# A change to a kernel

A Trainium2 kernel in raw Bass. Each change is traced through the code before it is run; then its result is given, and at the end why.

## The inputs

From the reference program:

~~~python
D_MODEL = 1024
BATCH = 1
SEQ = 256
DEPTH = 2
N_MIXERS = 2
ATTN_Q_HEADS = 16
ATTN_KV_HEADS = 2
ATTN_HEAD_DIM = 64
WINDOW = 128
ATTN_BLOCK = 128
RET_HEADS = 4
RET_QK_DIM = D_MODEL // RET_HEADS
RET_V_DIM = 2 * D_MODEL // RET_HEADS
RET_CHUNK = 128
ROPE_BASE = 10000.0
FFN_DIM = 2816
DEEPNORM_ALPHA = (2.0 * DEPTH) ** 0.25
DEEPNORM_BETA = (8.0 * DEPTH) ** -0.25
LN_EPS = 1e-5
GN_EPS = 1e-6
NEG_INF = -1e30
N_ATTN_LAYERS = (DEPTH + 1) // 2
N_RET_LAYERS = DEPTH // 2
ATTN_QKV_DIM = (ATTN_Q_HEADS + 2 * ATTN_KV_HEADS) * ATTN_HEAD_DIM
RET_PROJ_DIM = 2 * RET_HEADS * RET_QK_DIM + 2 * RET_HEADS * RET_V_DIM
kernel_name = "hybrid_swa_sink_retention_macaron_deepnorm"
_drawn_inputs = setup_inputs
def setup_inputs(seed: int = 0) -> dict:
    key = jax.random.key(seed)
    ks = jax.random.split(key, 14)
    f32 = jnp.float32
    D, F = D_MODEL, FFN_DIM
    nrm = lambda k, shape, s: jax.random.normal(k, shape, f32) * s
    return {
        "x": nrm(ks[0], (BATCH, SEQ, D), 1.0),
        "ln_g": 1.0 + nrm(ks[1], (DEPTH, 3, D), 0.02),
        "ln_b": nrm(ks[2], (DEPTH, 3, D), 0.02),
        "ffn1_w_gate_up": nrm(ks[3], (DEPTH, D, 2 * F), D ** -0.5),
        "ffn1_w_down": nrm(ks[4], (DEPTH, F, D), F ** -0.5 * DEEPNORM_BETA),
        "ffn2_w_gate_up": nrm(ks[5], (DEPTH, D, 2 * F), D ** -0.5),
        "ffn2_w_down": nrm(ks[6], (DEPTH, F, D), F ** -0.5 * DEEPNORM_BETA),
        "attn_w_qkv": nrm(ks[7], (N_ATTN_LAYERS, D, ATTN_QKV_DIM), D ** -0.5),
        "attn_b_qkv": nrm(ks[8], (N_ATTN_LAYERS, ATTN_QKV_DIM), 0.02),
        "attn_sinks": nrm(ks[9], (N_ATTN_LAYERS, ATTN_Q_HEADS), 1.0),
        "attn_w_o": nrm(ks[10], (N_ATTN_LAYERS, ATTN_Q_HEADS * ATTN_HEAD_DIM, D),
                        (ATTN_Q_HEADS * ATTN_HEAD_DIM) ** -0.5 * DEEPNORM_BETA),
        "attn_b_o": nrm(ks[11], (N_ATTN_LAYERS, D), 0.02),
        "ret_w_qkvg": nrm(ks[12], (N_RET_LAYERS, D, RET_PROJ_DIM), D ** -0.5),
        "ret_w_o": nrm(ks[13], (N_RET_LAYERS, RET_HEADS * RET_V_DIM, D),
                       (RET_HEADS * RET_V_DIM) ** -0.5 * DEEPNORM_BETA),
    }
def setup_inputs(seed=0):
    import zlib
    import numpy as np
    out = dict(_drawn_inputs(seed))
    spreads = {}
    factors = {'attn_b_qkv': 7.742, 'attn_sinks': 5.93, 'attn_b_o': 3.71}
    for name, (base, spread) in spreads.items():
        noise = np.random.default_rng([zlib.crc32(name.encode()), seed]).standard_normal(out[name].shape)
        drawn = base * np.exp(spread * noise) if base else spread * noise
        out[name] = __import__('jax').numpy.asarray(drawn.astype(out[name].dtype))
    for name, factor in factors.items():
        out[name] = (out[name] * factor).astype(out[name].dtype)
    return out
~~~

## The kernel

This version passes the check below. Parts that the changes do not touch are left out, as marked.

~~~python
import concourse.bass as bass
from concourse import mybir
from contextlib import ExitStack
P = 128
D = 1024
SEQ = 256
NT = SEQ // P
KD = D // P
FFN = 2816
HC = 256
NCH = FFN // HC
KF = FFN // P
NH, NKV, DH = 16, 2, 64
NB = NH // 2
RH, RQ, RV = 4, 256, 512
SLOT = 2048
RING = 4
BANK = 512
ALPHA = (2.0 * 2) ** 0.25
LN_EPS, GN_EPS = 1e-5, 1e-6
FFN_SLOTS = 2 * NCH + KF // 2
ATT_SLOTS = 1 + 4 + 4
RET_SLOTS = 24 + 8
FFN_BASE = [0, FFN_SLOTS + ATT_SLOTS, 2 * FFN_SLOTS + ATT_SLOTS, 3 * FFN_SLOTS + ATT_SLOTS + RET_SLOTS]
ATT_BASE = FFN_SLOTS
RET_BASE = 3 * FFN_SLOTS + ATT_SLOTS
N_SLOTS = 4 * FFN_SLOTS + ATT_SLOTS + RET_SLOTS
FFN_NORM = [0, 2, 3, 5]
ATT_NORM, RET_NORM = 1, 4
N_NORMS = 6
END_SLOT = [FFN_SLOTS, ATT_BASE + ATT_SLOTS, FFN_BASE[1] + FFN_SLOTS, FFN_BASE[2] + FFN_SLOTS,
            RET_BASE + RET_SLOTS, N_SLOTS]
def trunk(nc, x, weights, norm_rows, norm_cols, att_cols, sinks, att_rows, ident_in, mask_in, rope_in, decay_in, out):
    f32 = mybir.dt.float32
    f32r = mybir.dt.float32r
    ALU = mybir.AluOpType
    ACT = mybir.ActivationFunctionType
    AX = mybir.AxisListType
    ctx = ExitStack()
    with ctx:
        def sb(name, shape, dt=f32, within=ctx):
            return within.enter_context(nc.sbuf_tensor(name, shape, dt))
        def sem(name):
            return ctx.enter_context(nc.semaphore(name))
        w_raw = sb("w_raw", [P, RING, SLOT])
        w_hi = sb("w_hi", [P, RING, SLOT], f32r)
        w_lo = sb("w_lo", [P, RING, SLOT], f32r)
        xT_hi = sb("xT_hi", [P, KD, SEQ], f32r)
        xT_lo = sb("xT_lo", [P, KD, SEQ], f32r)
        x_nat = sb("x_nat", [P, NT, D])
        z = sb("z", [P, NT, D])
        xT_full = sb("xT_full", [P, KD, P])
        gain_row = sb("gain_row", [P, D])
        bias_row = sb("bias_row", [P, D])
        cols = sb("cols", [P, 2, N_NORMS, KD])
        stats = sb("stats", [P, NT, 2, 6])
        moments = sb("moments", [P, NT, 2])
        rstd = sb("rstd", [P, NT, 1])
        eps_pow = sb("eps_pow", [P, 3])
        ident = sb("ident", [P, P])
        gn_stats = sb("gn_stats", [P, NT, 6])
        gn_moments = sb("gn_moments", [P, NT, 2])
        gn_rstd = sb("gn_rstd", [P, NT, 1])
        def ffn_tensors(f):
            with ExitStack() as r:
                return [sb(f"{n}{f}", s, d, r) for n, s, d in (
                    ("hT_hi", [P, KF, SEQ], f32r), ("hT_lo", [P, KF, SEQ], f32r),
                    ("silu_gate", [P, NT, HC], f32), ("h_nat", [P, NT, HC], f32))]
        ffn_bufs = [ffn_tensors(f) for f in range(4)]
        with ExitStack() as r:
            oT_hi = sb("oT_hi", [P, NB, SEQ], f32r, r)
            oT_lo = sb("oT_lo", [P, NB, SEQ], f32r, r)
            q_nat = sb("q_nat", [P, NT, BANK], f32, r)
            qT = sb("qT", [P, NB, SEQ], f32, r)
            k_twice = sb("k_twice", [P, NT, NKV, 2, DH], f32, r)
# ... lines 76 to 92 left out
        with ExitStack() as r:
# ... lines 94 to 99 left out
            with ExitStack() as early:
                rqkT = sb("rqkT", [P, 16, SEQ], f32, early)
                by_cos = sb("by_cos", [P, BANK], f32, early)
                by_sin = sb("by_sin", [P, BANK], f32, early)
                rot = sb("rot", [P, NT, BANK], f32, early)
            gT_hi = sb("gT_hi", [P, 16, SEQ], f32r, r)
            gT_lo = sb("gT_lo", [P, 16, SEQ], f32r, r)
        ps = [ctx.enter_context(nc.psum_tensor(f"bank{b}", [P, BANK], f32)) for b in range(8)]
        O = [[ps[7], ps[6]], [ps[1], ps[0]]]
        Y = [[ps[4 + 2 * t + n] for n in range(2)] for t in range(NT)]
# ... lines 110 to 115 left out
        cols_loaded = sem("cols_loaded")
        rows_loaded = sem("rows_loaded")
        att_consts = sem("att_consts")
        ret_consts = sem("ret_consts")
        hi_ready = sem("hi_ready")
        lo_ready = sem("lo_ready")
        slots_used = sem("slots_used")
        y_ready = sem("y_ready")
        sums_ready = sem("sums_ready")
        stats_ready = sem("stats_ready")
        var_ready = sem("var_ready")
        rstd_ready = sem("rstd_ready")
        xhat_ready = sem("xhat_ready")
        xT_psum = sem("xT_psum")
        xT_a_full = sem("xT_a_full")
        xT_a_hi = sem("xT_a_hi")
        xT_b_full = sem("xT_b_full")
        xT_b_hi = sem("xT_b_hi")
        xT_ready = sem("xT_ready")
        x_scaled = sem("x_scaled")
        xnat_ready = sem("xnat_ready")
        res_ready = sem("res_ready")
        eps_ready = sem("eps_ready")
        silu_ready = sem("silu_ready")
        h_ready = sem("h_ready")
# ... lines 141 to 183 left out
        def used(s):
            return s + 1
        block = ctx.enter_context(nc.Block())
        @block.sync
        def _(sp):
            def load(s, i=0):
                if s >= RING:
                    sp.wait_ge(lo_ready, s - RING + 1 + RING * i)
                sp.dma_start(w_raw[:, s % RING, :], weights[bass.ds((s + RING * i) * P, P), :]).then_inc(raw_loaded[s % RING], 16)
            for k in range(4):
                at = slice(k * BANK, (k + 1) * BANK)
                sp.dma_start(w_raw[:, 0, at], weights[0:P, at]).then_inc(first_raw[k] if k < 3 else raw_loaded[0], 16)
            for s in range(1, RING):
                load(s)
            sp.dma_start(cols[:], norm_cols).then_inc(cols_loaded, 16)
            with sp.Fori(0, N_SLOTS // RING - 1) as i:
                for s in range(RING, 2 * RING):
# ... lines 201 to 203 left out
            for t in range(NT):
                for n in range(2):
                    sp.wait_ge(out_ready, 2 * t + n + 1)
                    sp.dma_start(out[t * P:(t + 1) * P, n * BANK:(n + 1) * BANK],
                                 z[:, t, n * BANK:(n + 1) * BANK]).then_inc(out_stored, 16)
            sp.wait_ge(out_stored, 16 * 2 * NT)
        @block.tensor
        def _(pe):
            def three(bank, hi, lo, whi, wlo, start, stop):
                nc.tensor.matmul(bank, hi, whi, start=start, stop=False)
                nc.tensor.matmul(bank, hi, wlo, start=False, stop=False)
                return nc.tensor.matmul(bank, lo, whi, start=False, stop=stop)
            def part(s, t, width, act_hi, act_lo, k, at, banks, start, stop, halves=None):
                tok = slice(t * P, (t + 1) * P)
                for n in halves or range(len(banks)):
                    w = slice(at * width + n * BANK, at * width + min(width, (n + 1) * BANK))
                    done = three(banks[n][:, 0:min(width, BANK)], act_hi[:, k, tok], act_lo[:, k, tok],
                                 w_hi[:, s % RING, w], w_lo[:, s % RING, w], start, stop)
                return done
            def wait_slot(s, i=0):
                pe.wait_ge(lo_ready, s + 1 + RING * i)
            def x_transposes(number, t, src):
                for half in range(2):
                    if number >= NT:
                        pe.wait_ge(xhat_ready, 2 * (number - NT) + half + 1)
                    for k in range(4):
                        f = slice((4 * half + k) * P, (4 * half + k + 1) * P)
                        done = nc.tensor.transpose(ps[2 * half + t][:, k * P:(k + 1) * P], src[:, t, f], ident[:])
                    done.then_inc(xT_psum, 1)
            def norm_number(norm, t):
                return NT * (norm + 1) + t
            def opening(base, spec, norm):
                for t in range(NT):
                    number = norm_number(norm, t)
                    for j, (width, banks, parts) in enumerate(spec):
                        if t == 0 and j == 2:
                            if norm < 0:
                                pe.wait_ge(x_loaded[1], 16)
                            x_transposes(norm_number(norm, 1), 1, x_nat if norm < 0 else z)
                        if t == 0 and base + j > 0:
                            wait_slot(base + j)
                        for k0, first, last in parts:
                            if (j, k0) in ((0, 0), (0, 4), (1, 4)):
                                pe.wait_ge(xT_ready, 2 * number + 1 + k0 // 4)
                            for k in range(4):
                                if t == 0 and base + j == 0:
                                    pe.wait_ge(*((first_lo, k + 1) if k < 3 else (lo_ready, 1)))
                                done = part(base + j, t, width, xT_hi, xT_lo, k0 + k, k0 + k - parts[0][0], [banks[t]],
                                            first and k == 0, last and k == 3)
                        if t == 1:
                            done.then_inc(slots_used, 1)
            def closing(base, act_hi, act_lo, k0, norm, parted=None):
                for t in range(NT):
                    if parted:
                        pe.wait_ge(oT_ready, parted + t + 1)
                    for n in range(2):
                        for j in range(2):
                            if t == 0 and n == 0:
# ... lines 262 to 264 left out
                            for k in range(2):
                                done = part(base + j, t, D, act_hi, act_lo, k0 + 2 * j + k, k, Y[t], False,
                                            j == 1 and k == 1, halves=(n,))
                            if t == 1 and n == 1:
                                done.then_inc(slots_used, 1)
                        if (t, n) != (1, 1):
                            done.then_inc(y_ready, 1)
            def output_slot(s, act_hi, act_lo, k0, first, between=None):
                wait_slot(s)
                for t in range(NT):
                    if t and between:
                        between()
                    for k in range(2):
                        done = part(s, t, D, act_hi, act_lo, k0 + k, k, Y[t], first and k == 0, False)
                done.then_inc(slots_used, 1)
            def half_chunk(s, half, banks, i=0, between=None):
                wait_slot(s, i)
                for t in range(NT):
                    if t and between:
                        between()
                    for k in range(4):
                        done = part(s, t, BANK, xT_hi, xT_lo, 4 * half + k, k, [banks[t]],
                                    half == 0 and k == 0, half == 1 and k == 3)
                done.then_inc(slots_used, 1)
            def ffn(f):
# ... lines 290 to 292 left out
                def h_transposes(c, bank, i=0):
                    pe.wait_ge(h_ready, 2 * (NCH * f + c) + 2 + 4 * i)
                    for b in range(2):
                        for t in range(NT):
                            done = nc.tensor.transpose(bank[:, (2 * b + t) * P:(2 * b + t + 1) * P],
                                                       h_nat[:, t, b * P:(b + 1) * P], ident[:])
                    done.then_inc(hT_psum, 1)
                opening(base, [(BANK, pair[0], [(0, True, False)]), (BANK, pair[0], [(4, False, True)]),
                               (BANK, pair[1], [(0, True, False)])], FFN_NORM[f] - 1)
                half_chunk(base + 3, 1, pair[1])
                h_transposes(0, ps[4])
# ... lines 304 to 326 left out
                def k_transposes():
                    pe.wait_ge(kv_nat, NT)
                    for g in range(NKV):
                        for t in range(NT):
                            done = nc.tensor.transpose(ps[0][:, (2 * g + t) * P:(2 * g + t + 1) * P],
                                                       k_twice[:, t, g, :, :].rearrange("p a b -> p (a b)"), ident[:])
                    done.then_inc(kT_psum, 1)
                def q_transposes(n):
                    pe.wait_ge(q_nat_ready, n + 1)
                    for b in range(4):
                        for t in range(NT):
                            c = (2 * (b % 2) + t) * P
                            done = nc.tensor.transpose(ps[(2, 6)[n] + b // 2][:, c:c + P], q_nat[:, t, b * P:(b + 1) * P], ident[:])
                    done.then_inc(qT_psum, 1)
# ... lines 341 to 404 left out
            def retention():
                base = RET_BASE
                pair = [[ps[0], ps[1]], [ps[2], ps[3]]]
                def rot_transposes(c):
                    pe.wait_ge(rot_ready, 2 * c + 2)
                    if c:
                        pe.wait_ge(rqkT_ready, c)
                    for b in range(4):
                        for t in range(NT):
                            col = (2 * (b % 2) + t) * P
                            done = nc.tensor.transpose(ps[4 + b // 2][:, col:col + P], rot[:, t, b * P:(b + 1) * P], ident[:])
                    done.then_inc(rqkT_psum, 1)
                def ret_scores(h):
                    bank = ps[6 + h % 2]
                    if h >= 2:
                        pe.wait_ge(scT_ready, h - 1)
                    for half in range(2):
                        nc.tensor.matmul(bank[:, 0:256], rqkT[:, 8 + 2 * h + half, 0:P], rqkT[:, 2 * h + half, :],
                                         start=half == 0, stop=half == 1)
                    for half in range(2):
                        done = nc.tensor.matmul(bank[:, 256:384], rqkT[:, 8 + 2 * h + half, P:SEQ],
                                                rqkT[:, 2 * h + half, P:SEQ], start=half == 0, stop=half == 1)
                    done.then_inc(scT_psum, 1)
                def ret_values(h):
                    pe.wait_ge(scT_ready, RH)
                    pe.wait_ge(rv_ready, 2 * h + 2)
                    if h:
                        pe.wait_ge(yn_ready, 2 * h)
                    nc.tensor.matmul(ps[6][:], scT[:, h, 0:P], rv[:, 0, :], start=True, stop=True)
                    nc.tensor.matmul(ps[7][:], scT[:, h, P:2 * P], rv[:, 0, :], start=True, stop=False)
                    nc.tensor.matmul(ps[7][:], scT[:, h, 2 * P:3 * P], rv[:, 1, :], start=False, stop=True).then_inc(ry_psum, 1)
                def gated_transposes(h, banks):
                    pe.wait_ge(gated_ready, 2 * h + 2)
                    if h:
                        pe.wait_ge(gT_ready, h)
                    for b in range(4):
                        for t in range(NT):
                            col = (2 * (b % 2) + t) * P
                            done = nc.tensor.transpose(banks[b // 2][:, col:col + P], y_nat[:, t, b * P:(b + 1) * P], ident[:])
                    done.then_inc(gT_psum, 1)
# ... lines 445 to 496 left out
        def _(act):
            def split_hi(s, i=0):
                if s >= N_SLOTS:
                    return
                act.wait_ge(raw_loaded[s % RING], 16 * (s // RING + 1) + 16 * i)
                if s >= RING:
                    act.wait_ge(slots_used, used(s - RING) + RING * i)
                nc.scalar.activation(w_hi[:, s % RING, :], w_raw[:, s % RING, :], ACT.Copy).then_inc(hi_ready, 1)
            def first_slot_hi(k):
                act.wait_ge(first_raw[k] if k < 3 else raw_loaded[0], 16)
                at = slice(k * BANK, (k + 1) * BANK)
                nc.scalar.activation(w_hi[:, 0, at], w_raw[:, 0, at], ACT.Copy).then_inc(first_hi if k < 3 else hi_ready, 1)
            def first_x_hi(t):
                act.wait_ge(xT_psum, 2 * t + 2)
                nc.scalar.activation(xT_hi[:, 4:8, t * P:(t + 1) * P], ps[2 + t][:].rearrange("p (k q) -> p k q", k=4),
                                     ACT.Copy).then_inc(xT_b_hi, 1)
            def norm_hi(norm, t):
                number = NT * (norm + 1) + t
                act.wait_ge(xT_psum, 2 * number + 2)
                act.wait_ge(xT_ready, 2 * number)
                act.wait_ge(cols_loaded, 16)
                for k in range(4, 8):
                    done = nc.scalar.activation(xT_full[:, k, :], ps[2 + t][:, (k - 4) * P:(k - 3) * P], ACT.Identity,
                                                bias=cols[:, 1, norm, k:k + 1], scale=cols[:, 0, norm, k:k + 1])
                done.then_inc(xT_b_full, 1)
                act.wait_ge(xT_b_full, NT * norm + t + 1)
                nc.scalar.activation(xT_hi[:, 4:8, t * P:(t + 1) * P], xT_full[:, 4:8, :], ACT.Copy).then_inc(xT_b_hi, 1)
            def ffn(f):
                base = FFN_BASE[f]
                hT_hi, _, silu_gate, _ = ffn_bufs[f]
                def silu(c, i=0):
                    act.wait_ge(slots_used, used(base + 2 * c + 1) + RING * i)
                    if f or c:
                        act.wait_ge(h_ready, 2 * (NCH * f + c) + 4 * i)
                    for t in range(NT):
                        nc.scalar.activation(silu_gate[:, t, :], ps[2 * (c % 2) + t][:, 0:HC], ACT.Silu).then_inc(silu_ready, 1)
                def hidden_hi(c, bank, i=0):
                    act.wait_ge(hT_psum, NCH * f + c + 1 + 2 * i)
                    at = bass.ds(2 * c + 4 * i, 2) if not isinstance(i, int) else slice(2 * c, 2 * c + 2)
                    nc.scalar.activation(hT_hi[:, at, :], bank[:].rearrange("p (b q) -> p b q", b=2), ACT.Copy).then_inc(hT_hi_ready, 1)
                split_hi(base + 3)
                split_hi(base + 4)
# ... lines 539 to 551 left out
                split_hi(base + 2 * NCH + 2)
                silu(NCH - 1)
                split_hi(base + 2 * NCH + 3)
                hidden_hi(NCH - 1, ps[0])
                for s in range(2 * NCH + 4, FFN_SLOTS + 2):
                    split_hi(base + s)
                ending(FFN_NORM[f])
            def ending(norm):
                if norm == N_NORMS - 1:
                    return
                norm_hi(norm, 0)
                split_hi(END_SLOT[norm] + 2)
                norm_hi(norm, 1)
            def attention():
                base = ATT_BASE
                def q_copy(n):
                    act.wait_ge(slots_used, used(base + (2, 4)[n]))
                    if n:
                        act.wait_ge(qT_psum, 1)
                    for t in range(NT):
                        done = nc.scalar.activation(q_nat[:, t, :], ps[(2, 6)[n] + t][:], ACT.Copy)
                    done.then_inc(q_nat_ready, 1)
                def exps(b):
                    act.wait_ge(peaks_ready, b + 1)
                    for i, (c, w) in enumerate(((0, 256), (256, 256), (512, P), (640, P))):
                        nc.scalar.activation(probs[:, b % 4, c:c + w], probs[:, b % 4, c:c + w], ACT.Exp, scale=-1.0,
                                             bias=neg_peak[:, b % 4, i:i + 1], accum_out=sums[:, b % 4, i:i + 1])
                    nc.scalar.activation(sink_exp[:, b % 4, :], sink_less[:, b % 4, :], ACT.Exp).then_inc(exps_ready, 1)
                def pT1_copy(b):
                    act.wait_ge(pT_psum, b + 1)
                    if b == 4:
                        act.wait_ge(o_psum, 2)
                    nc.scalar.activation(pT1[:, :, :, b % 4, :].rearrange("p k j q -> p j k q"),
                                         ps[2][:].rearrange("p (j k q) -> p j k q", j=2, k=2), ACT.Copy).then_inc(pT1_ready, 1)
                def o_hi(g):
                    for t in range(NT):
                        act.wait_ge(o_psum, 2 * g + t + 1)
                        nc.scalar.activation(oT_hi[:, 4 * g:4 * g + 4, t * P:(t + 1) * P],
                                             O[g][t][:].rearrange("p (b q) -> p b q", b=4), ACT.Copy).then_inc(oT_hi_ready, 1)
# ... lines 591 to 597 left out
                for g in range(NKV):
                    for j in range(2):
                        rows = slice(j * DH, (j + 1) * DH)
                        done = nc.scalar.activation(kT[rows, g, j, :], ps[0][rows, g * SEQ:(g + 1) * SEQ], ACT.Identity,
                                                    bias=bq_col[rows, NB + g:NB + g + 1])
                done.then_inc(kT_ready, 1)
                split_hi(base + 6)
# ... lines 605 to 630 left out
                def rqk_copy(c):
                    act.wait_ge(rqkT_psum, c + 1)
                    for half in range(2):
                        done = nc.scalar.activation(rqkT[:, 4 * c + 2 * half:4 * c + 2 * half + 2, :],
                                                    ps[4 + half][:].rearrange("p (b q) -> p b q", b=2), ACT.Copy)
                    done.then_inc(rqkT_ready, 1)
                def v_copy(h):
                    act.wait_ge(slots_used, used(base + 9 + 4 * h))
                    if h:
                        act.wait_ge(ry_psum, h)
                    for t in range(NT):
                        nc.scalar.activation(rv[:, t, :], ps[t][:], ACT.Copy).then_inc(rv_ready, 1)
                def silu_of_g(h):
                    act.wait_ge(slots_used, used(base + 11 + 4 * h))
                    if h:
                        act.wait_ge(gated_ready, 2 * h)
                    for t in range(NT):
                        nc.scalar.activation(silu_g[:, t, :], ps[2 + t][:], ACT.Silu).then_inc(silu_g_ready, 1)
                def gated_hi(h, banks):
                    act.wait_ge(gT_psum, h + 1)
                    for half in range(2):
                        nc.scalar.activation(gT_hi[:, 4 * h + 2 * half:4 * h + 2 * half + 2, :],
                                             banks[half][:].rearrange("p (b q) -> p b q", b=2), ACT.Copy).then_inc(gT_hi_ready, 1)
# ... lines 654 to 677 left out
            act.dma_start(x_nat[:, 0, :], x[0:P, :]).then_inc(x_loaded[0], 16)
            act.dma_start(ident[:], ident_in).then_inc(ident_loaded, 16)
            act.dma_start(x_nat[:, 1, :], x[P:2 * P, :]).then_inc(x_loaded[1], 16)
            first_slot_hi(0)
# ... lines 682 to 694 left out
        def _(dve):
            def split_lo(s, i=0):
                if s >= N_SLOTS:
                    return
                dve.wait_ge(hi_ready, s + 1 + RING * i)
                nc.vector.tensor_tensor(w_lo[:, s % RING, :], w_raw[:, s % RING, :], w_hi[:, s % RING, :],
                                        ALU.subtract).then_inc(lo_ready, 1)
            def first_slot_lo(k):
                dve.wait_ge(first_hi if k < 3 else hi_ready, min(k, 2) + 1 if k < 3 else 1)
                at = slice(k * BANK, (k + 1) * BANK)
                nc.vector.tensor_tensor(w_lo[:, 0, at], w_raw[:, 0, at], w_hi[:, 0, at],
                                        ALU.subtract).then_inc(first_lo if k < 3 else lo_ready, 1)
            def x_parts(number, t, source_a, source_b):
                tok = slice(t * P, (t + 1) * P)
                nc.vector.tensor_copy(xT_hi[:, 0:4, tok], source_a).then_inc(xT_a_hi, 1)
                dve.wait_ge(xT_a_hi, number + 1)
                nc.vector.tensor_tensor(xT_lo[:, 0:4, tok], source_a, xT_hi[:, 0:4, tok], ALU.subtract).then_inc(xT_ready, 1)
                dve.wait_ge(xT_b_hi, number + 1)
                nc.vector.tensor_tensor(xT_lo[:, 4:8, tok], source_b, xT_hi[:, 4:8, tok], ALU.subtract).then_inc(xT_ready, 1)
            def first_x(t):
                dve.wait_ge(xT_psum, 2 * t + 1)
                x_parts(t, t, *(ps[2 * half + t][:].rearrange("p (k q) -> p k q", k=4) for half in range(2)))
            def norm_sum(norm, t, n):
                index = NT * norm + t
                if (t, n) == (1, 1):
                    dve.wait_ge(slots_used, END_SLOT[norm])
                else:
                    dve.wait_ge(y_ready, 3 * norm + 2 * t + n + 1)
                if n == 0 and norm == 0:
                    dve.wait_ge(x_loaded[t], 16)
                elif n == 0:
                    dve.wait_ge(xnat_ready, index - 1)
                if n == 0 and norm == ATT_NORM:
                    dve.wait_ge(res_ready, t + 1)
                half = slice(n * BANK, (n + 1) * BANK)
                nc.vector.scalar_tensor_tensor(z[:, t, half], x_nat[:, t, half], 1.0 if norm == ATT_NORM else ALPHA,
                                               Y[t][n][:], ALU.mult, ALU.add).then_inc(sums_ready, 1)
                dve.wait_ge(sums_ready, 4 * index + 2 * n + 1)
                nc.vector.bn_stats(stats[:, t, n, :], z[:, t, half]).then_inc(sums_ready, 1)
            def norm_moments(norm, t):
                dve.wait_ge(sums_ready, 4 * (NT * norm + t) + 4)
                nc.vector.bn_aggr(moments[:, t, :], stats[:, t, :, :].rearrange("p a b -> p (a b)")).then_inc(stats_ready, 1)
            def norm_apply(norm, t):
                dve.wait_ge(rstd_ready, NT * norm + t + 1)
                for n in range(2):
                    half = slice(n * BANK, (n + 1) * BANK)
                    nc.vector.tensor_scalar(z[:, t, half], z[:, t, half], moments[:, t, 0:1], rstd[:, t, :],
                                            ALU.subtract, ALU.mult).then_inc(xhat_ready, 1)
            def norm_parts(norm, t):
                number = NT * (norm + 1) + t
                dve.wait_ge(xT_psum, 2 * number + 1)
                dve.wait_ge(cols_loaded, 16)
                dve.wait_ge(xT_ready, 2 * number)
                for k in range(4):
                    done = nc.vector.tensor_scalar(xT_full[:, k, :], ps[t][:, k * P:(k + 1) * P],
                                                   cols[:, 0, norm, k:k + 1], cols[:, 1, norm, k:k + 1], ALU.mult, ALU.add)
                done.then_inc(xT_a_full, 1)
                dve.wait_ge(xT_a_full, NT * norm + t + 1)
                x_parts(number, t, xT_full[:, 0:4, :], xT_full[:, 4:8, :])
            def ending(norm):
                if norm == N_NORMS - 1:
                    return
                for n in range(2):
                    norm_sum(norm, 0, n)
                norm_moments(norm, 0)
                norm_apply(norm, 0)
                norm_sum(norm, 1, 0)
                norm_parts(norm, 0)
                norm_sum(norm, 1, 1)
                norm_moments(norm, 1)
                split_lo(END_SLOT[norm] + 2)
                norm_apply(norm, 1)
                norm_parts(norm, 1)
            def last_norm():
                norm = N_NORMS - 1
                for t in range(NT):
                    for n in range(2):
                        norm_sum(norm, t, n)
                    norm_moments(norm, t)
                    dve.wait_ge(rows_loaded, 32 * N_NORMS)
                    dve.wait_ge(stats_ready, NT * norm + t + 1)
                    for n in range(2):
                        half = slice(n * BANK, (n + 1) * BANK)
                        nc.vector.scalar_tensor_tensor(z[:, t, half], z[:, t, half], moments[:, t, 0:1], gain_row[:, half],
                                                       ALU.subtract, ALU.mult).then_inc(out_step, 1)
                    dve.wait_ge(rstd_ready, NT * norm + t + 1)
                    for n in range(2):
                        half = slice(n * BANK, (n + 1) * BANK)
                        dve.wait_ge(out_step, 2 * t + n + 1)
                        nc.vector.scalar_tensor_tensor(z[:, t, half], z[:, t, half], rstd[:, t, :], bias_row[:, half],
                                                       ALU.mult, ALU.add).then_inc(out_ready, 1)
            def ffn(f):
                base = FFN_BASE[f]
                hT_hi, hT_lo, silu_gate, h_nat = ffn_bufs[f]
                def gate(c, i=0):
                    if f or c:
                        dve.wait_ge(hT_psum, NCH * f + c + 2 * i)
                    for t in range(NT):
                        dve.wait_ge(silu_ready, 2 * (NCH * f + c) + t + 1 + 4 * i)
                        nc.vector.scalar_tensor_tensor(h_nat[:, t, :], ps[2 * (c % 2) + t][:, HC:2 * HC], 0.5,
                                                       silu_gate[:, t, :], ALU.mult, ALU.mult).then_inc(h_ready, 1)
                def hidden_lo(c, bank, i=0):
                    dve.wait_ge(hT_hi_ready, NCH * f + c + 1 + 2 * i)
                    at = bass.ds(2 * c + 4 * i, 2) if not isinstance(i, int) else slice(2 * c, 2 * c + 2)
                    nc.vector.tensor_tensor(hT_lo[:, at, :], bank[:].rearrange("p (b q) -> p b q", b=2), hT_hi[:, at, :],
                                            ALU.subtract).then_inc(hT_ready, 1)
                split_lo(base + 3)
                split_lo(base + 4)
# ... lines 803 to 822 left out
            def attention():
                base = ATT_BASE
                step = [0]
                def link(instruction):
                    step[0] += 1
                    instruction.then_inc(soft_step, 1)
                    dve.wait_ge(soft_step, step[0])
                def q_scaled(n):
                    dve.wait_ge(qT_psum, n + 1)
                    for b in range(4):
                        done = nc.vector.tensor_scalar(qT[:, 4 * n + b, :], ps[(2, 6)[n] + b // 2][:, (b % 2) * SEQ:(b % 2 + 1) * SEQ],
                                                       bq_col[:, 4 * n + b:4 * n + b + 1], -DH ** -0.5, ALU.add, ALU.mult)
                    done.then_inc(qT_ready, 1)
                def peaks(b):
# ... lines 837 to 852 left out
                    nc.vector.tensor_tensor(sink_less[:, b % 4, :], neg_peak[:, b % 4, :], neg_sink[:, b, :],
                                            ALU.subtract).then_inc(peaks_ready, 1)
                def totals(b):
                    dve.wait_ge(exps_ready, b + 1)
                    link(nc.vector.tensor_tensor(total[:, b % 4, :], sums[:, b % 4, :], sink_exp[:, b % 4, :], ALU.add))
                    nc.vector.reciprocal(inv[:, b % 4, :], total[:, b % 4, :]).then_inc(inv_ready, 1)
                def pT0_copy(b):
                    dve.wait_ge(pT_psum, b + 1)
                    if b == 4:
                        dve.wait_ge(o_psum, 1)
                    nc.vector.tensor_copy(pT0[:, :, b % 4, :], ps[3][:, 0:256].rearrange("p (j q) -> p j q", j=2)).then_inc(pT0_ready, 1)
                def o_lo(g):
                    for t in range(NT):
                        dve.wait_ge(oT_hi_ready, 2 * g + t + 1)
                        at = (slice(None), slice(4 * g, 4 * g + 4), slice(t * P, (t + 1) * P))
                        nc.vector.tensor_tensor(oT_lo[at], O[g][t][:].rearrange("p (b q) -> p b q", b=4),
                                                oT_hi[at], ALU.subtract).then_inc(oT_ready, 1)
                nc.vector.memset(kT[:], 0.0).then_inc(kz_ready, 1)
                dve.wait_ge(att_consts, 16 * 5)
# ... lines 872 to 874 left out
                for t in range(NT):
                    for j in range(2):
                        nc.vector.tensor_copy(k_twice[:, t, :, j, :], ps[t][:, 0:P].rearrange("p (g d) -> p g d", g=NKV))
                    nc.vector.tensor_tensor(v_nat[:, t, :], ps[t][:, P:2 * P], bv_row[:], ALU.add).then_inc(kv_nat, 1)
                split_lo(base + 4)
                for t in range(NT):
                    dve.wait_ge(xnat_ready, t + 1)
                    nc.vector.scalar_tensor_tensor(x_nat[:, t, :], x_nat[:, t, :], ALPHA, bo_row[:], ALU.mult,
                                                   ALU.add).then_inc(res_ready, 1)
                q_scaled(0)
                split_lo(base + 5)
# ... lines 886 to 918 left out
            def retention():
                base = RET_BASE
                step = [0]
                def turn(c):
# ... lines 923 to 925 left out
                    for t in range(NT):
# ... lines 927 to 931 left out
                        nc.vector.tensor_tensor(by_sin[:].rearrange("p (h f) -> p h f", f=P), halves, sin,
                                                ALU.mult).then_inc(rot_step, 1)
                        c4, s4, r4 = (a.rearrange("p (h e f) -> p h e f", h=2, e=2) for a in (by_cos[:], by_sin[:], rot[:, t, :]))
                        dve.wait_ge(rot_step, step[0] + 1)
                        nc.vector.tensor_tensor(r4[:, :, 0, :], c4[:, :, 0, :], s4[:, :, 1, :], ALU.subtract).then_inc(rot_step, 1)
                        nc.vector.tensor_tensor(r4[:, :, 1, :], s4[:, :, 0, :], c4[:, :, 1, :], ALU.add).then_inc(rot_ready, 1)
                        step[0] += 2
                def decayed(h):
                    dve.wait_ge(scT_psum, h + 1)
                    nc.vector.tensor_tensor(scT[:, h, :], ps[6 + h % 2][:, 0:384], decay[:, h, :], ALU.mult).then_inc(scT_ready, 1)
                def group_stats(h):
                    dve.wait_ge(ry_psum, h + 1)
                    for t in range(NT):
                        nc.vector.bn_stats(gn_stats[:, t, :], ps[6 + t][:]).then_inc(gn_step, 1)
                    for t in range(NT):
                        dve.wait_ge(gn_step, 2 * h + t + 1)
                        nc.vector.bn_aggr(gn_moments[:, t, :], gn_stats[:, t, :]).then_inc(gn_stats_ready, 1)
                def group_norm(h):
                    dve.wait_ge(gn_rstd_ready, 2 * h + 2)
                    if h:
                        dve.wait_ge(gT_psum, h)
                    for t in range(NT):
                        nc.vector.tensor_scalar(y_nat[:, t, :], ps[6 + t][:], gn_moments[:, t, 0:1], gn_rstd[:, t, :],
                                                ALU.subtract, ALU.mult).then_inc(yn_ready, 1)
                def gated(h):
                    for t in range(NT):
                        dve.wait_ge(silu_g_ready, 2 * h + t + 1)
                        dve.wait_ge(yn_ready, 2 * h + t + 1)
                        nc.vector.tensor_tensor(y_nat[:, t, :], y_nat[:, t, :], silu_g[:, t, :], ALU.mult).then_inc(gated_ready, 1)
                def gated_lo(h, banks):
                    for half in range(2):
                        dve.wait_ge(gT_hi_ready, 2 * h + half + 1)
                        at = slice(4 * h + 2 * half, 4 * h + 2 * half + 2)
                        done = nc.vector.tensor_tensor(gT_lo[:, at, :], banks[half][:].rearrange("p (b q) -> p b q", b=2),
                                                       gT_hi[:, at, :], ALU.subtract)
                    done.then_inc(gT_ready, 1)
                split_lo(base + 3)
# ... lines 969 to 1010 left out
            last_norm()
        @block.gpsimd
        def _(pool):
            def rows_for(norm):
                for j, row in enumerate((gain_row, bias_row)):
                    pool.dma_start(row[:], norm_rows[j, norm:norm + 1, :].broadcast_to([P, D])).then_inc(rows_loaded, 16)
            def reciprocal_roots(norm):
                for t in range(NT):
                    index = NT * norm + t
                    pool.wait_ge(stats_ready, index + 1)
                    nc.gpsimd.tensor_tensor(rstd[:, t, :], moments[:, t, 1:2], eps_pow[:, 0:1], ALU.add).then_inc(var_ready, 1)
                    pool.wait_ge(var_ready, index + 1)
                    nc.gpsimd.tensor_tensor(rstd[:, t, :], rstd[:, t, :], eps_pow[:, 2:3], ALU.pow).then_inc(rstd_ready, 1)
            def residual(norm):
                pool.wait_ge(rows_loaded, 32 * (norm + 1))
                for t in range(NT):
                    index = NT * norm + t
                    pool.wait_ge(xhat_ready, 2 * index + 2)
                    nc.gpsimd.tensor_tensor(x_nat[:, t, :], z[:, t, :], gain_row[:], ALU.mult).then_inc(x_scaled, 1)
                    pool.wait_ge(x_scaled, index + 1)
                    nc.gpsimd.tensor_tensor(x_nat[:, t, :], x_nat[:, t, :], bias_row[:], ALU.add).then_inc(xnat_ready, 1)
            def norm_of(norm, loads=None):
                reciprocal_roots(norm)
                if loads:
                    pool.wait_ge(slots_used, END_SLOT[norm])
                    loads()
                if norm < N_NORMS - 1:
                    residual(norm)
                    pool.wait_ge(xnat_ready, NT * (norm + 1))
                    rows_for(norm + 1)
            def attention_constants():
                pool.dma_start(mask[:], mask_in).then_inc(att_consts, 16)
                pool.dma_start(bq_col[:], att_cols).then_inc(att_consts, 16)
                pool.dma_start(sink[:], sinks).then_inc(att_consts, 16)
                pool.dma_start(bv_row[:], att_rows[0:1, D:D + NKV * DH].broadcast_to([P, NKV * DH])).then_inc(att_consts, 16)
                pool.dma_start(bo_row[:], att_rows[0:1, 0:D].broadcast_to([P, D])).then_inc(att_consts, 16)
            def retention_constants():
                pool.dma_start(rope[:], rope_in).then_inc(ret_consts, 16)
                pool.dma_start(decay[:], decay_in).then_inc(ret_consts, 16)
            nc.gpsimd.memset(eps_pow[:, 0:1], LN_EPS)
            nc.gpsimd.memset(eps_pow[:, 1:2], GN_EPS)
            nc.gpsimd.memset(eps_pow[:, 2:3], -0.5).then_inc(eps_ready, 1)
            pool.wait_ge(eps_ready, 1)
            rows_for(0)
            norm_of(0, attention_constants)
            for b in range(NB):
                pool.wait_ge(inv_ready, b + 1)
                for at, i, w in ((0, 0, 2 * P), (4 * P, 2, P)):
                    p = probs[:, b % 4, at:at + 2 * w].rearrange("p (j k) -> p j k", j=2)
                    done = nc.gpsimd.tensor_tensor(p, p, inv[:, b % 4, i:i + 2, None].broadcast_to([P, 2, w]), ALU.mult)
                done.then_inc(probs_ready, 1)
            norm_of(1)
            norm_of(2)
            norm_of(3, retention_constants)
            for h in range(RH):
                for t in range(NT):
                    index = NT * h + t
                    pool.wait_ge(gn_stats_ready, index + 1)
                    nc.gpsimd.tensor_tensor(gn_rstd[:, t, :], gn_moments[:, t, 1:2], eps_pow[:, 1:2], ALU.add).then_inc(gn_var, 1)
                    pool.wait_ge(gn_var, index + 1)
                    nc.gpsimd.tensor_tensor(gn_rstd[:, t, :], gn_rstd[:, t, :], eps_pow[:, 2:3], ALU.pow).then_inc(gn_rstd_ready, 1)
            norm_of(4)
            norm_of(5)
def pack_slots(w, columns):
    import numpy as np
    k = w.shape[0] // P
    blocks = w.reshape(k, P, -1)[:, :, columns]
    per_slot = SLOT // len(columns)
    assert k % per_slot == 0
    return np.transpose(blocks.reshape(k // per_slot, per_slot, P, len(columns)), (0, 2, 1, 3)).reshape(-1, P, SLOT)
def kernel(x, ln_g, ln_b, ffn1_w_gate_up, ffn1_w_down, ffn2_w_gate_up, ffn2_w_down,
# ... lines 1082 to 1086 left out
    def add_ffn(w_gate_up, w_down):
        for c in range(NCH):
            at = np.arange(c * HC, (c + 1) * HC)
            slots.append(pack_slots(w_gate_up, np.concatenate([at, FFN + at])))
        slots.append(pack_slots(w_down, np.arange(D)))
# ... lines 1092 to 1116 left out
    ident = np.eye(P, dtype=f)
# ... lines 1118 to 1131 left out
    handles = {n: nc.dram_tensor(n, a.shape, f32, kind="ExternalInput").ap() for n, a in arrays.items()}
    out = nc.dram_tensor("out", (SEQ, D), f32, kind="ExternalOutput").ap()
# ... lines 1134 to 1137 left out
~~~

## The check

Each version is built for the chip and then run in the instruction-level simulator with its race detector on. The run must end, and the outputs must be finite and agree with the reference within bounds. A version can fail by a data race, a semaphore race, a deadlock, NaN or inf, wrong values, a read of memory that it has not written, or a refusal by the build. The simulator fills memory that was never written with NaN and refuses most reads of bytes that still belong to an earlier tile. The race detector takes semaphore waits and drains, with what follows from them, as order. Queue order serves between TensorE's matmuls and transposes, except in the row-tile case below; on another engine it does not order a compute instruction's write after an earlier compute instruction's read, whatever the distance. It also counts as data races, when nothing orders them, two engines on one PSUM bank and 32-partition quadrant, reads included; two matmuls from different row tiles of one tiling mode into one bank and quadrant; and two Pool instructions in which different Q7 cores both read or both write the same 16 partitions, the cores being counted from each operand's start partition. A wait on an engine's compute instruction covers its earlier compute instructions. Most reads of SBUF or PSUM bytes last written under another tensor's name are refused, padding included.

## Change 1, to the kernel above

~~~diff
--- before.py
+++ after.py
@@ -56,6 +56,7 @@
         stats = sb("stats", [P, NT, 2, 6])
         moments = sb("moments", [P, NT, 2])
         rstd = sb("rstd", [P, NT, 1])
+        shift = sb("shift", [P, 1])
         eps_pow = sb("eps_pow", [P, 3])
         ident = sb("ident", [P, P])
         gn_stats = sb("gn_stats", [P, NT, 6])
@@ -125,6 +126,7 @@
         stats_ready = sem("stats_ready")
         var_ready = sem("var_ready")
         rstd_ready = sem("rstd_ready")
+        shift_ready = sem("shift_ready")
         xhat_ready = sem("xhat_ready")
         xT_psum = sem("xT_psum")
         xT_a_full = sem("xT_a_full")
@@ -243,9 +245,9 @@
                         if t == 0 and base + j > 0:
                             wait_slot(base + j)
                         for k0, first, last in parts:
-                            if (j, k0) in ((0, 0), (0, 4), (1, 4)):
-                                pe.wait_ge(xT_ready, 2 * number + 1 + k0 // 4)
                             for k in range(4):
+                                if (j, k0 + k) in ((0, 0), (0, 2), (0, 4), (1, 4)):
+                                    pe.wait_ge(xT_ready, 3 * number + 1 + (k0 + k) // 2)
                                 if t == 0 and base + j == 0:
                                     pe.wait_ge(*((first_lo, k + 1) if k < 3 else (lo_ready, 1)))
                                 done = part(base + j, t, width, xT_hi, xT_lo, k0 + k, k0 + k - parts[0][0], [banks[t]],
@@ -513,7 +515,7 @@
             def norm_hi(norm, t):
                 number = NT * (norm + 1) + t
                 act.wait_ge(xT_psum, 2 * number + 2)
-                act.wait_ge(xT_ready, 2 * number)
+                act.wait_ge(xT_ready, 3 * number)
                 act.wait_ge(cols_loaded, 16)
                 for k in range(4, 8):
                     done = nc.scalar.activation(xT_full[:, k, :], ps[2 + t][:, (k - 4) * P:(k - 3) * P], ACT.Identity,
@@ -561,6 +563,11 @@
                     return
                 norm_hi(norm, 0)
                 split_hi(END_SLOT[norm] + 2)
+                act.wait_ge(shift_ready, norm + 1)
+                for n in range(2):
+                    half = slice(n * BANK, (n + 1) * BANK)
+                    nc.scalar.activation(z[:, 1, half], z[:, 1, half], ACT.Identity, bias=shift[:],
+                                         scale=rstd[:, 1, :]).then_inc(xhat_ready, 1)
                 norm_hi(norm, 1)
             def attention():
                 base = ATT_BASE
@@ -704,16 +711,21 @@
                 at = slice(k * BANK, (k + 1) * BANK)
                 nc.vector.tensor_tensor(w_lo[:, 0, at], w_raw[:, 0, at], w_hi[:, 0, at],
                                         ALU.subtract).then_inc(first_lo if k < 3 else lo_ready, 1)
-            def x_parts(number, t, source_a, source_b):
+            def low_parts(number, t, source):
                 tok = slice(t * P, (t + 1) * P)
-                nc.vector.tensor_copy(xT_hi[:, 0:4, tok], source_a).then_inc(xT_a_hi, 1)
-                dve.wait_ge(xT_a_hi, number + 1)
-                nc.vector.tensor_tensor(xT_lo[:, 0:4, tok], source_a, xT_hi[:, 0:4, tok], ALU.subtract).then_inc(xT_ready, 1)
                 dve.wait_ge(xT_b_hi, number + 1)
-                nc.vector.tensor_tensor(xT_lo[:, 4:8, tok], source_b, xT_hi[:, 4:8, tok], ALU.subtract).then_inc(xT_ready, 1)
+                nc.vector.tensor_tensor(xT_lo[:, 4:8, tok], source, xT_hi[:, 4:8, tok], ALU.subtract).then_inc(xT_ready, 1)
+            def both_parts(number, t, k, source):
+                at = (slice(None), slice(k, k + 2), slice(t * P, (t + 1) * P))
+                nc.vector.tensor_copy(xT_hi[at], source).then_inc(xT_a_hi, 1)
+                dve.wait_ge(xT_a_hi, 2 * number + k // 2 + 1)
+                nc.vector.tensor_tensor(xT_lo[at], source, xT_hi[at], ALU.subtract).then_inc(xT_ready, 1)
             def first_x(t):
                 dve.wait_ge(xT_psum, 2 * t + 1)
-                x_parts(t, t, *(ps[2 * half + t][:].rearrange("p (k q) -> p k q", k=4) for half in range(2)))
+                a, b = (ps[2 * half + t][:].rearrange("p (k q) -> p k q", k=4) for half in range(2))
+                for k in (0, 2):
+                    both_parts(t, t, k, a[:, k:k + 2, :])
+                low_parts(t, t, b)
             def norm_sum(norm, t, n):
                 index = NT * norm + t
                 if (t, n) == (1, 1):
@@ -729,8 +741,9 @@
                 half = slice(n * BANK, (n + 1) * BANK)
                 nc.vector.scalar_tensor_tensor(z[:, t, half], x_nat[:, t, half], 1.0 if norm == ATT_NORM else ALPHA,
                                                Y[t][n][:], ALU.mult, ALU.add).then_inc(sums_ready, 1)
-                dve.wait_ge(sums_ready, 4 * index + 2 * n + 1)
-                nc.vector.bn_stats(stats[:, t, n, :], z[:, t, half]).then_inc(sums_ready, 1)
+            def norm_stats(norm, t, n):
+                dve.wait_ge(sums_ready, 4 * (NT * norm + t) + 2 * n + 1)
+                nc.vector.bn_stats(stats[:, t, n, :], z[:, t, n * BANK:(n + 1) * BANK]).then_inc(sums_ready, 1)
             def norm_moments(norm, t):
                 dve.wait_ge(sums_ready, 4 * (NT * norm + t) + 4)
                 nc.vector.bn_aggr(moments[:, t, :], stats[:, t, :, :].rearrange("p a b -> p (a b)")).then_inc(stats_ready, 1)
@@ -744,32 +757,37 @@
                 number = NT * (norm + 1) + t
                 dve.wait_ge(xT_psum, 2 * number + 1)
                 dve.wait_ge(cols_loaded, 16)
-                dve.wait_ge(xT_ready, 2 * number)
-                for k in range(4):
-                    done = nc.vector.tensor_scalar(xT_full[:, k, :], ps[t][:, k * P:(k + 1) * P],
-                                                   cols[:, 0, norm, k:k + 1], cols[:, 1, norm, k:k + 1], ALU.mult, ALU.add)
-                done.then_inc(xT_a_full, 1)
-                dve.wait_ge(xT_a_full, NT * norm + t + 1)
-                x_parts(number, t, xT_full[:, 0:4, :], xT_full[:, 4:8, :])
+                dve.wait_ge(xT_ready, 3 * number)
+                for k in (0, 2):
+                    for i in (k, k + 1):
+                        done = nc.vector.tensor_scalar(xT_full[:, i, :], ps[t][:, i * P:(i + 1) * P],
+                                                       cols[:, 0, norm, i:i + 1], cols[:, 1, norm, i:i + 1], ALU.mult, ALU.add)
+                    done.then_inc(xT_a_full, 1)
+                    dve.wait_ge(xT_a_full, 2 * (NT * norm + t) + k // 2 + 1)
+                    both_parts(number, t, k, xT_full[:, k:k + 2, :])
+                low_parts(number, t, xT_full[:, 4:8, :])
             def ending(norm):
                 if norm == N_NORMS - 1:
                     return
                 for n in range(2):
                     norm_sum(norm, 0, n)
+                    norm_stats(norm, 0, n)
                 norm_moments(norm, 0)
                 norm_apply(norm, 0)
                 norm_sum(norm, 1, 0)
                 norm_parts(norm, 0)
+                norm_stats(norm, 1, 0)
                 norm_sum(norm, 1, 1)
+                norm_stats(norm, 1, 1)
                 norm_moments(norm, 1)
                 split_lo(END_SLOT[norm] + 2)
-                norm_apply(norm, 1)
                 norm_parts(norm, 1)
             def last_norm():
                 norm = N_NORMS - 1
                 for t in range(NT):
                     for n in range(2):
                         norm_sum(norm, t, n)
+                        norm_stats(norm, t, n)
                     norm_moments(norm, t)
                     dve.wait_ge(rows_loaded, 32 * N_NORMS)
                     dve.wait_ge(stats_ready, NT * norm + t + 1)
@@ -1021,6 +1039,8 @@
                     nc.gpsimd.tensor_tensor(rstd[:, t, :], moments[:, t, 1:2], eps_pow[:, 0:1], ALU.add).then_inc(var_ready, 1)
                     pool.wait_ge(var_ready, index + 1)
                     nc.gpsimd.tensor_tensor(rstd[:, t, :], rstd[:, t, :], eps_pow[:, 2:3], ALU.pow).then_inc(rstd_ready, 1)
+                pool.wait_ge(rstd_ready, NT * (norm + 1))
+                nc.gpsimd.tensor_scalar(shift[:], moments[:, 1, 0:1], rstd[:, 1, :], -1.0, ALU.mult, ALU.mult).then_inc(shift_ready, 1)
             def residual(norm):
                 pool.wait_ge(rows_loaded, 32 * (norm + 1))
                 for t in range(NT):
~~~

### Trace

1. The diff in order.
   - New `shift` [P,1] and semaphore `shift_ready`.
   - `opening`: the `xT_ready` wait moves into the k loop, with threshold `3 * number + 1 + (k0 + k) // 2` and a new wait point (0,2).
   - `norm_hi`: the wait becomes `3 * number`.
   - ACT `ending`: two activations write z[:,1,:] in place and increment `xhat_ready`.
   - `x_parts` is split into `low_parts` and `both_parts` (k pairs 0 and 2). `first_x` calls them on PSUM slices.
   - `norm_sum` loses its bn_stats, which becomes `norm_stats`.
   - `norm_parts` interleaves reads of ps[t] with the pair splits.
   - DVE `ending` drops `norm_apply(norm, 1)` and moves the statistics. `last_norm` calls `norm_stats`.
   - Pool computes `shift` after the two roots.

2. Arithmetic of `shift`. Pool writes moments[:,1,0] * rstd[:,1] * -1, and ACT computes rstd * z + shift = (z - mean) * rstd. That equals the removed tensor_scalar up to rounding. All Pool operands are SBUF [P,1] fp32. Pool waits `rstd_ready` at NT*(norm+1): 2 for norm 0, 6 for norm 2, 12 for norm 5, which is the total at each of those points. Its own rstd write is therefore complete before the read.

3. Is `shift` or rstd[:,1] overwritten while ACT reads it? Norm 1's Pool writes follow `residual(0)`, which waits `xhat_ready` at 2*1+2 = 4 for t=1, the second ACT increment. Norm 5's write follows `residual(4)`, which waits 20. moments[:,1] is rewritten by DVE only in the next norm, after `norm_parts(norm, 1)` has waited on `xT_psum`. Those transposes needed the ACT results, which needed `shift_ready`. Both reuses are ordered.

4. `xhat_ready` now has two incrementing engines. In norm 0 DVE supplies 1 and 2, ACT 3 and 4. Can ACT increment before DVE is done? ACT waits `shift_ready` 1, which follows Pool's wait on `stats_ready` 2. That comes from the DVE bn_aggr for t=1, issued after `norm_apply(0, 0)`, and a wait on it covers the earlier DVE instructions. In norm 1, DVE's 5 and 6 follow its own `xT_psum` wait, which PE reached only after seeing 4. Each threshold has one possible set of increments.

5. z[:,1]. ACT overwrites it after `shift_ready`, which lies behind bn_aggr, which waited for `sums_ready` 4*index+4, so bn_stats has finished. The next `norm_sum` for t=1 waits `xnat_ready` index-1 = 2*norm, covering both Pool residuals of the previous norm. PE's transposes were covered by `xT_psum`. This closes.

6. `sums_ready` order. For t=1 the sequence is sum(0), parts, stats(0), sum(1), stats(1), with increments at 4*index+1, +2, +3, +4. The statistics wait at +1 and +3. For index 0 the waits are 1 and 3; for index 11 they are 45 and 47. Counts agree.

7. `xT_ready` counts. Number 0 gives 1, 2, 3; number 1 gives 4, 5, 6; `norm_parts` at number 2 waits 6; number 11 waits 33. `xT_a_hi` is waited at 2*number+1 and +2, matching one increment per pair. `xT_a_full` for norm 0, t=0 is waited at 1 and 2, for norm 4, t=1 at 19 and 20. The data in xT_hi and xT_lo that each PE wait admits is therefore written: k 0 and 1 at 3n+1, k 2 and 3 at 3n+2, k 4 to 7 at 3n+3.

8. The wait also protected something else. Which bank does PE write once it passes? FFN's call is `opening(base, [(BANK, pair[0], ...` and the definition of pair falls in left-out lines. The printed consumers fix it: `silu(0)` reads `ps[2 * (c % 2) + t][:, 0:HC]` and `gate(0)` reads `ps[2 * (c % 2) + t][:, HC:2 * HC]`, so chunk 0 is in ps[t], all 512 columns. Attention likewise reads its first products in `ps[t][:, 0:P]` and `ps[t][:, P:2 * P]`.

9. Those same banks hold the transposes. `x_transposes` writes `ps[2 * half + t]`, so half 0 of token tile t is in ps[t]. Before the change `norm_parts` read all four blocks of ps[t] before `x_parts` raised the first `xT_ready` of the number, so PE's threshold 2n+1 came after DVE's last read of ps[t].

10. After the change, hand-run number 4, t=0 (norm 1, ahead of FFN 1). DVE waits `xT_ready` 12, reads ps[0] columns 0:256 into xT_full[:,0:2], copies, subtracts and raises `xT_ready` to 13. Only then does it issue the tensor_scalar reads of ps[0] columns 256:384 and 384:512. PE at j=0, k=0 waits for 3*4+1 = 13 and issues the start=True matmul `banks[n][:, 0:min(width, BANK)]`, which writes ps[0] columns 0:512. The wait for 14 comes only at k=2, after six matmuls into ps[0].

11. Does another PE wait order this? At t=0, j=0 there is `wait_slot(base)`, lo_ready ≥ base+1. The printed DVE `ending` issues only `split_lo(END_SLOT[norm] + 2)`, after `norm_parts(norm, 0)`. base equals END_SLOT[norm], so that slot's split precedes the ending and orders nothing about ps[0]. xT_psum is PE's own signal. No printed wait ahead of these matmuls has a threshold depending on DVE's k = 2, 3 reads.

12. The t=1 case is alike. Number 5: PE passes at 16 and writes ps[1], while DVE still has blocks 2 and 3 of ps[1] to read before it raises 17. Here t is not 0, so no slot wait stands there at all.

13. At number 0, `first_x` has the same shape: the second `both_parts` reads a[:,2:4] in ps[0] twice after `xT_ready` 1. There PE also waits `first_lo` 1, and the place of `first_slot_lo(0)` in DVE's program is in left-out lines, so that instance may or may not be covered. The normed openings do not depend on it.

14. The Trainium skill's PSUM page says a TensorE write and a VectorE read in one bank and quadrant at once collide, and that PSUM must be guarded by bank. Here both the bank and the bytes in columns 256:512 overlap, with nothing ordering them. Transposed activations could also be overwritten before DVE takes them, but wrong values would be a consequence of the race.

15. Forecast: the new ACT normalisation and its counters hold. The early `xT_ready` release lets PE overwrite ps[t] while DVE still has half of it to read. The missing order exists on every schedule, so the race detector should report a data race on PSUM first.

Verdict before the run: it fails with a data race (chance of passing: 4 in 100).

### Result

The version failed with a data race.

~~~text
PsumBankConflict: PSUM bank conflict (core 0): PE WRITE(bank1) and the earlier DVE READ(bank1) both use PSUM bank 1, partitions 0-31, and nothing orders them: the earlier instruction is DVE instruction #14 and engine PE is only synchronized with DVE instructions through #13.
Prior Instruction I-4928 : DVE TensorCopy out=[dt.float32r@xT_hi_set+640:[[2048, 128], [256, 2], [1, 128]]] in=[dt.float32@bank1_set+256:[[512, 128], [1, 256]]]  update:S[xT_a_hi]++1
Current Instruction I-193 :  PE Matmult wait:S[xT_ready]>=4 out=[dt.float32@bank1_set:[[512, 128], [1, 512]]] in=[dt.float32r@w_hi_set:[[8192, 128], [1, 512]], dt.float32r@xT_hi_set+128:[[2048, 128], [1, 128]]] start_tensor_calc=True stop_tensor_calc=False tile_size=(128, 128) tile_position=(0, 0) 
~~~

## Trying a fix

Steps 9 and 10 found the mechanism. The message is number 1: `xT_ready` >= 4 covers DVE through #13, while #14 copies bank1 from column 256. Both bank-reading places need mending: `norm_parts` by issuing all four reads first, `first_x`, whose subtracts also read PSUM, by PE waiting 3n+2.

~~~diff
--- before.py
+++ after.py
@@ -248,5 +248,5 @@
                             for k in range(4):
                                 if (j, k0 + k) in ((0, 0), (0, 2), (0, 4), (1, 4)):
-                                    pe.wait_ge(xT_ready, 3 * number + 1 + (k0 + k) // 2)
+                                    pe.wait_ge(xT_ready, 3 * number + 1 + max((k0 + k) // 2, int(norm < 0)))
                                 if t == 0 and base + j == 0:
                                     pe.wait_ge(*((first_lo, k + 1) if k < 3 else (lo_ready, 1)))
@@ -764,4 +764,5 @@
                                                        cols[:, 0, norm, i:i + 1], cols[:, 1, norm, i:i + 1], ALU.mult, ALU.add)
                     done.then_inc(xT_a_full, 1)
+                for k in (0, 2):
                     dve.wait_ge(xT_a_full, 2 * (NT * norm + t) + k // 2 + 1)
                     both_parts(number, t, k, xT_full[:, k:k + 2, :])
~~~

Numbers 0 and 1 now wait for 2 and 5, after the last subtract from ps[t]. Later numbers keep 3n+1, which now follows all four reads of ps[t]. Counts stay the same, and two pending `xT_a_full` increments resemble the existing `gn_step` pattern. No new cycle arises. The remaining risk is a second fault in the ACT normalisation or in left-out lines, hidden by this early race. Chance of passing: 88 in 100.

The patched version passed the check.

The patched version passed the check and was not run on a chip. The patch cures the fault: the first product into ps[t] now waits for DVE's last read of it. It gives up the two-block early start for number 1, and in `norm_parts` the first release waits for two more reads. The `norm_parts` hunk was not tested alone, and its race was never reported.

## Why change 1 failed

The rule is that accesses by two engines to one PSUM bank and 32-partition quadrant must be ordered; here no wait put PE's write of ps[t] after DVE's last read of what the transposes left there. It follows from the check's text and from the Trainium skill's PSUM page. Before the change `xT_ready` rose for the first time in a number only after DVE's last read of ps[t], so the signal for finished data also guarded the bank.

A chip could be harmed too. The code leaves columns 256:512 open to being overwritten before they are read, and that page makes a TensorE write against a VectorE read in one bank and quadrant a hardware error with wrong data.

The trace in hindsight. The forecast was right. Steps 9 and 10 decided it: the old wait also protected ps[t], and the new one passes with half the bank unread. Step 10 traced number 4; the checker stopped earlier, at number 1.

One reason in step 4 is false. It says DVE's `xT_psum` wait before its norm 1 increments follows PE seeing `xhat_ready` 4. That wait, in `norm_parts(0, 1)`, is for 7, which PE raises after half 0 of number 3, having seen only 3. The order step 4 claims still holds: `low_parts` then waits `xT_b_hi` 4, which ACT raises after its own increments 3 and 4.

Step 13 examined only number 0 and left its cover open. It did not take up number 1, where the `first_lo` wait is absent. The failing run does not settle the normed openings, and the pass of the patched version does not show that they raced before.

Step 8 inferred the bank of the first product from its readers because the definition of pair in ffn was left out; the message confirms bank 1 for t=1. Step 11 placed the slot's split before the ending, which rests on left-out lines.

To carry over. When a signal that announces finished data is raised earlier or in pieces, check whether the consumer's wait on it also guarded the source PSUM bank, and count which reads of that bank still follow the first increment.
